# Modulated block with Fourier and convolution mixing, then a sixteen-expert MoE

A Trainium2 kernel in Tile, and a series of changes to it. Each change is traced through the code, then its result is given.

The kernel normalises and modulates `x`, mixes it through convolution, gate and Fourier branches, and stores the residual in `x2_d` and the expert input in `h2_d`. A router picks `CAP` tokens for each of 16 experts by searching for a threshold on the probabilities, 32 or 4 candidates a step. Each expert gathers its tokens, multiplies high and low float32r parts on TensorE into the PSUM tile `y`, scales the result into `ys`, and scatter-adds it to `x2_d`; the last expert instead normalises and writes the output. Weights stream through the `raw` rings: `unit` splits one tile into `whi` and `wlo` halves and calls `fetch` once. Tracked tile dependences and the slots of each tag order the engines and DMAs.

## The inputs

The reference program's inputs, by name, type and shape:

~~~text
x: float32 [1, 1024, 1024]
c: float32 [1, 1024]
w_ada: float32 [1, 1024, 6144]
b_ada: float32 [1, 6144]
g_norm_mix: float32 [1, 1024]
w_in: float32 [1, 1024, 5632]
b_gate: float32 [1, 2048]
w_fourier: float32 [1, 512, 1024]
w_conv: float32 [1, 3, 1024]
w_conv_out: float32 [1, 1024, 1024]
w_o: float32 [1, 1024, 1024]
g_norm_moe: float32 [1, 1024]
w_router: float32 [1, 1024, 16]
b_router: float32 [1, 16]
w_gate_e: float32 [1, 16, 1024, 2048]
w_up_e: float32 [1, 16, 1024, 2048]
w_down_e: float32 [1, 16, 2048, 1024]
g_final: float32 [1024]
~~~

## The kernel

This version passes the check below. Parts that the changes do not touch are left out, as marked.

~~~python
import numpy as np
import concourse.bass as bass
import concourse.tile as tile
from concourse import mybir
F32 = mybir.dt.float32
F32R = mybir.dt.float32r
BF16 = mybir.dt.bfloat16
I32 = mybir.dt.int32
AF = mybir.ActivationFunctionType
OP = mybir.AluOpType
AX = mybir.AxisListType
PSUM = bass.MemoryType.PSUM
P = 128
D = 1024
S = 1024
KD = D // P
ST = S // P
NE = 16
DE = 2048
EPS = 1e-6
CAP = 2 * S // NE
STEPS0 = [(32 * i, 32) for i in range(6)]
STEPS1 = [(192 + 4 * i, 4) for i in range(15)]
NJS = 192 + 60
NRA, NRB, NRC, NWO = 9, 5, 3, 6
NWS = 3
NSH = 7
FIN = ((7, 0), (7, 2), (6, 4), (2, 6))
def host_tables():
    f = {}
    p = np.arange(P)
    f["ident"] = np.eye(P)
    f["ones"] = np.ones((P, P))
    f["tri"] = (p[:, None] < p[None, :]).astype(np.float64)
    f["slot"] = np.broadcast_to(p[None, :] - 999.0, (P, P))
    f["tok"] = np.stack([np.broadcast_to(np.arange(ST)[None, :], (P, ST)),
                         np.broadcast_to(p[:, None], (P, ST))], 2).reshape(P, 2 * ST)
    f["neghalf"] = np.full((P, 2), -0.5)
    f["nmask"] = np.where(p % 64, 1.0, 0.0)[:, None]
    f["alts"] = np.stack([(-1.0) ** p, np.zeros(P)], 1)
    f["one2"] = np.broadcast_to(np.array([[1.0, 0.0]]), (P, 2))
    f["altk"] = np.broadcast_to(((-1.0) ** np.arange(512))[None, :], (P, 512))
    c = np.arange(P)[:, None]
    nrm = 1.0 / np.sqrt(1024.0 * 128.0)
    m = np.arange(66)[None, :]
    ang = 2 * np.pi * ((c * m) % 128) / 128
    f["dfte"] = np.where(m <= 64, np.cos(ang), 0.0) * nrm
    f["dfto"] = (np.sin(ang) * nrm)[:, 0:64]
    seg, col, parts = {}, 0, []
    for k, v in f.items():
        seg[k] = (col, col + v.shape[1])
        col += v.shape[1]
        parts.append(np.asarray(v, np.float32))
    s = np.arange(512)[:, None]
    k = np.arange(512)[None, :]
    ang = 2 * np.pi * ((s * k) % 1024) / 1024
    idx = np.zeros((P, 4), np.int64)
    r = np.arange(64)
    for pr in range(2):
        for h in range(2):
            g = 2 * pr + h
            idx[64 * h + r, 2 * pr] = g * 128 + r
            idx[64 * h + r, 2 * pr + 1] = g * 128 + (128 - r) % 128
    js = [np.arange(1 << b) << (30 - b * (i + 1)) for b, n in ((5, 6), (2, 15)) for i in range(n)]
    idx = np.concatenate([idx, np.broadcast_to(np.concatenate(js)[None, :], (P, NJS))], 1)
    return (seg, np.ascontiguousarray(np.concatenate(parts, 1)),
            np.cos(ang).astype(np.float32), np.sin(ang).astype(np.float32),
            np.ascontiguousarray(idx.astype(np.int32)))
SEG, TF, TCOS, TSIN, TIDX = host_tables()
class Block:
    def __init__(self, tc, io, out, dbg=None):
        self.tc = tc
        self.nc = tc.nc
        self.io = io
        self.out = out
        self.dbg = dbg or {}
    def split(self, hi, lo, src):
        self.nc.scalar.activation(hi, src, AF.Copy)
        self.nc.vector.tensor_tensor(lo, src, hi, op=OP.subtract)
    def seg(self, name):
        a, b = SEG[name]
        return self.io["tf"][:, a:b]
    def mm3(self, outs, lhs, rhs, first=True, last=True):
        nc = self.nc
        lh, ll = lhs
        for n, o in enumerate(outs):
            rh, rl = rhs[n]
            nc.tensor.matmul(o, lhsT=lh, rhs=rh, start=first, stop=False)
        for n, o in enumerate(outs):
            rh, rl = rhs[n]
            nc.tensor.matmul(o, lhsT=lh, rhs=rl, start=False, stop=False)
        for n, o in enumerate(outs):
            rh, rl = rhs[n]
            nc.tensor.matmul(o, lhsT=ll, rhs=rh, start=False, stop=last)
    def ramp(self, pool, tmp):
        nc = self.nc
        io = self.io
        b = self.B
        hf = pool.tile([P, KD, 512], F32, name="hf")
        hg = pool.tile([P, 4, 512], F32, name="hg")
        A = self.cpool.tile([P, KD], F32, name="scale")
        B = self.cpool.tile([P, KD], F32, name="shift")
        def load_x(t):
            x = tmp.tile([P, D], F32, name="x", bufs=4)
            nc.sync.dma_start(out=x, in_=io["x"][0, t * P:(t + 1) * P, :])
            return x
        def norm(x):
            sq = tmp.tile([P, D], BF16, name="sq")
            ss = pool.tile([P, 1], F32, name="ss", bufs=4)
            nc.scalar.activation(sq, x, AF.Square, accum_out=ss)
            rs = self.rstd(pool, ss, "x")
            d = pool.tile([P, P], F32, name="diag", bufs=4)
            nc.vector.tensor_scalar(d, self.ident, rs, None, op0=OP.mult)
            return x, d
        def turn(xs, k):
            ps = self.pss.tile([P, 512], F32, name="sm")
            for i, (x, d) in enumerate(xs):
                nc.tensor.matmul(ps[:, i * P:(i + 1) * P], lhsT=x[:, k * P:(k + 1) * P], rhs=d, start=True, stop=True)
            return ps
        def load_ada(h):
            ws = []
            for k in range(KD):
                w = self.ld.tile([P, 2, 512], F32, name="ld")
                nc.sync.dma_start(out=w, in_=io["w_ada"][0, k * P:(k + 1) * P, 0:2048]
                                  .rearrange("p (a h n) -> p h a n", a=2, h=2)[:, h])
                yield w
        def ada(h):
            acc = tmp.tile([P, 2, 512], F32, name="acc", bufs=2)
            for k, w in enumerate(load_ada(h)):
                if k == 0:
                    nc.vector.tensor_scalar(acc, w, self.cact[:, 0:1], None, op0=OP.mult)
                else:
                    nc.vector.scalar_tensor_tensor(acc, in0=w, scalar=self.cact[:, k:k + 1], in1=acc,
                                                   op0=OP.mult, op1=OP.add)
            return acc
        def modulation(h, acc):
            ps = self.pss.tile([P, 512], F32, name="sm")
            for a in range(2):
                for j in range(4):
                    nc.tensor.matmul(ps[:, 4 * a + j:4 * a + j + 1], lhsT=acc[:, a, j * P:(j + 1) * P],
                                     rhs=self.ones[:, 0:1], start=True, stop=True)
            hs = slice(4 * h, 4 * h + 4)
            nc.vector.tensor_tensor(B[:, hs], ps[:, 0:4], self.bada[:, hs], op=OP.add)
            nc.vector.tensor_tensor(A[:, hs], ps[:, 4:8], self.bada[:, 8 + 4 * h:12 + 4 * h], op=OP.add)
            nc.vector.scalar_tensor_tensor(A[:, hs], in0=A[:, hs], scalar=1.0, in1=self.gmix[:, hs],
                                           op0=OP.add, op1=OP.mult)
        def shape(h, k, q):
            if k % 2:
                nc.scalar.activation(h, h, AF.Identity, scale=A[:, k:k + 1], bias=B[:, k:k + 1])
                nc.scalar.activation(q[0][:, k % 4, :], h, AF.Copy)
            else:
                nc.scalar.activation(q[0][:, k % 4, :], h, AF.Identity, scale=A[:, k:k + 1], bias=B[:, k:k + 1])
                nc.vector.tensor_scalar(h, h, A[:, k:k + 1], B[:, k:k + 1], op0=OP.mult, op1=OP.add)
            nc.vector.tensor_tensor(q[1][:, k % 4, :], h, q[0][:, k % 4, :], op=OP.subtract)
        def halfprod(ps, w, q, first):
            for k in range(4):
                for i, (x, y) in enumerate(((w[0], q[0]), (w[0], q[1]), (w[1], q[0]))):
                    nc.tensor.matmul(ps, lhsT=x[:, k, :], rhs=y[:, k, :], start=first and k == 0 and i == 0,
                                     stop=not first and k == 3 and i == 2)
        def split_w(i, h, a):
            hi = self.wsp.tile([P, 4, P], F32R, name="wh")
            lo = self.wsp.tile([P, 4, P], F32R, name="wl")
            self.split(hi, lo, self.wpair[i][h][:, :, a * P:a * P + P])
            return hi, lo
# ... lines 165 to 179 left out
        pn = [[self.pab.tile([P, 512], F32, name=n) for n in ("pa", "pb", "pc")] for _ in range(2)]
# ... lines 181 to 196 left out
        for k in range(4):
            t1 = self.wsum.tile([P, 512], F32, name="s")
# ... lines 199 to 203 left out
        for k in range(4, 8):
            h22 = pool.tile([P, 512], F32, name="h22")
# ... lines 206 to 216 left out
        pn = [self.pab.tile([P, 512], F32, name=n) for n in ("pa", "pb")]
# ... lines 218 to 222 left out
    def sums(self, hf, hg):
        nc = self.nc
        b = self.B
        for k in range(4):
            t3 = hg[:, k, :]
            self.split(b["t3"][0][:, k, :], b["t3"][1][:, k, :], t3)
            nc.vector.tensor_tensor(hf[:, k, :], t3, hf[:, k, :], op=OP.add)
            self.split(b["t2"][0][:, k, :], b["t2"][1][:, k, :], hf[:, k, :])
            nc.vector.tensor_tensor(hf[:, k + 4, :], hf[:, k + 4, :], hf[:, k, :], op=OP.subtract)
            self.split(b["t4"][0][:, k, :], b["t4"][1][:, k, :], hf[:, k + 4, :])
    def load_pair(self, i, halves=(0, 1)):
        if i >= len(self.pairs):
            return
        nc = self.nc
        c0 = self.pairs[i]
        r = self.wpair.setdefault(i, {})
        for h in halves:
            if h not in r:
                r[h] = self.ld.tile([P, 4, 256], F32, name="ld")
                nc.sync.dma_start(out=r[h], in_=self.io["w_in"][0, 512 * h:512 * h + 512, c0:c0 + 256]
                                  .rearrange("(k p) n -> p k n", p=P))
    def split_pair(self, i):
# ... lines 245 to 249 left out
        def sp(x):
            hi = self.wsp.tile([P, 4, P], F32R, name="wh")
            lo = self.wsp.tile([P, 4, P], F32R, name="wl")
            self.split(hi, lo, x)
            return hi, lo
        def tt(x, y, op):
            o = self.wsum.tile([P, 4, P], F32, name="s")
            nc.vector.tensor_tensor(o, x, y, op=op)
            return o
# ... lines 259 to 266 left out
        yield sp(a22)
    def prod(self, o, a, b, first, last):
        nc = self.nc
        for k in range(4):
            for i, (x, y) in enumerate(((a[0], b[0]), (a[0], b[1]), (a[1], b[0]))):
                nc.tensor.matmul(o, lhsT=x[:, k, :], rhs=y[:, k, :], start=first and k == 0 and i == 0,
                                 stop=last and k == 3 and i == 2, skip_group_check=True)
    def project(self, i, c12, c21, c22):
        nc = self.nc
        w = self.split_pair(i)
        B = self.B
        pa = self.pab.tile([P, 512], F32, name="pa")
        pb = self.pab.tile([P, 512], F32, name="pb")
        pc = self.pab.tile([P, 512], F32, name="pc")
        p1 = self.p15.tile([P, 512], F32, name="p1")
        p5 = self.p15.tile([P, 512], F32, name="p5")
# ... lines 283 to 299 left out
    def fold_u(self, g, p0, p1):
        nc = self.nc
        u1 = self.p15.tile([P, 512], F32, name=("p1", "p5")[g % 2])
        nc.scalar.activation(u1, p1, AF.Copy)
        eo = self.ld.tile([P, D], F32, name="ld")
        nc.vector.tensor_copy(eo[:, 0:1], p0[:, 0:1])
        nc.vector.memset(eo[:, 512:513], 0.0)
        nc.vector.tensor_tensor(eo[:, 1:512], p0[:, 1:512], u1[:, 511:0:-1], op=OP.add)
        nc.vector.tensor_tensor(eo[:, 513:1024], p0[:, 1:512], u1[:, 511:0:-1], op=OP.subtract)
        nc.vector.tensor_copy(self.u512[:, g:g + 1], u1[:, 0:1])
        nc.gpsimd.dma_start(out=self.eo_d[g * P:(g + 1) * P, :], in_=eo)
    def ada_rest(self, pool, q):
        nc = self.nc
        io = self.io
        acc = pool.tile([P, D], F32, name="acc")
# ... lines 315 to 317 left out
        for k in range(KD):
            w = self.ld.tile([P, D], F32, name="ld")
# ... lines 320 to 323 left out
        row = pool.tile([1, D], F32, name="acc")
        for i in range(2):
            ps = self.pss.tile([P, 512], F32, name="sm")
# ... lines 327 to 330 left out
    def conv(self, pool, n, i):
        nc = self.nc
        def pair(i, t, o=0):
            return self.project(i, t[:, 0, 512 + o:1024 + o], t[:, 1, o:512 + o], t[:, 1, 512 + o:1024 + o])
        v = pool.tile([P, 2, S], F32, name="q", bufs=2)
        pa = pair(i, v)
        nc.scalar.activation(v[:, 0, 0:512], pa, AF.Copy)
        cv = pool.tile([P, 2, S + 2], F32, name="cv")
# ... lines 339 to 344 left out
        t = pool.tile([P, 2, S], F32, name="q", bufs=2)
# ... lines 346 to 352 left out
        b = pool.tile([P, 2, S], F32, name="q", bufs=2)
# ... lines 354 to 358 left out
    def gate(self, pool, n, i):
        nc = self.nc
        t = pool.tile([P, 2, S], F32, name="q", bufs=2)
        pa = self.project(i, t[:, 0, 512:1024], t[:, 1, 0:512], t[:, 1, 512:1024])
        nc.scalar.activation(t[:, 0, 0:512], pa, AF.Sigmoid, bias=self.bgate[:, 2 * n:2 * n + 1])
        nc.scalar.activation(t[:, 0, 512:1024], t[:, 0, 512:1024], AF.Sigmoid, bias=self.bgate[:, 2 * n:2 * n + 1])
        nc.scalar.activation(t[:, 1, :], t[:, 1, :], AF.Sigmoid, bias=self.bgate[:, 2 * n + 1:2 * n + 2])
        nc.gpsimd.dma_start(out=self.sg_d[256 * n:256 * n + 256, :].rearrange("(h p) s -> p h s", p=P), in_=t)
    def fourier(self, pool, tmp):
# ... lines 368 to 370 left out
        rf = tmp.tile([P, b - a], F32, name="rf")
        nc.gpsimd.dma_start(out=rf, in_=io["tf"][:, a:b])
        rr = tmp.tile([P, b - a], F32R, name="rr")
        nc.vector.tensor_copy(rr, rf)
        r = {n: rr[:, SEG[n][0] - a:SEG[n][1] - a] for n in ("alts", "one2", "altk")}
        idx = tmp.tile([P, 4], I32, name="fidx")
        nc.gpsimd.dma_start(out=idx, in_=io["ti"][:, 0:4])
        nmask = tmp.tile([P, 1], F32, name="nmask")
# ... lines 379 to 381 left out
        def load_table(n):
            raws[n] = []
            for i in range(2):
                raw = self.ld.tile([P, 2, 512], F32, name="ld")
                nc.sync.dma_start(out=raw, in_=io[n][256 * i:256 * i + 256, :].rearrange("(k p) n -> p k n", p=P))
                raws[n].append(raw)
        for g in range(4):
            eo = self.ld.tile([P, D], F32, name="ld")
# ... lines 390 to 392 left out
        vl = tmp.tile([P, 4, 96], F32, name="vl")
        rl = tmp.tile([1, 96], F32, name="rl")
# ... lines 395 to 397 left out
        def table(n):
            hi = pool.tile([P, 4, 512], F32R, name=n + "hi")
            lo = pool.tile([P, 4, 512], F32R, name=n + "lo")
            for i in range(2):
                self.split(hi[:, 2 * i:2 * i + 2, :], lo[:, 2 * i:2 * i + 2, :], raws[n][i])
            tab[n] = (hi, lo)
        pparts, qparts = [], []
        vs = {}
        def channel(g):
            pr, h = g // 2, g % 2
            if h == 0:
                vs[pr] = ([tmp.tile([P, 4, P], F32R, name="ve" + x, bufs=2) for x in "hl"],
                          [tmp.tile([P, 4, P], F32R, name="vo" + x, bufs=2) for x in "hl"],
                          [tmp.tile([1, P], F32R, name="row" + x, bufs=2) for x in "hl"])
# ... lines 412 to 414 left out
            eo = self.psm.tile([P, 2, 4, P], F32, name="mm")
# ... lines 416 to 421 left out
            rw = self.pss.tile([P, 512], F32, name="sm")
# ... lines 423 to 429 left out
        def posq(pr):
            vo = vs[pr][1]
            q = self.psm.tile([P, S], F32, name="mm")[:, 0:512]
            for st in range(4):
                self.mm3([q], (vo[0][:, st, :], vo[1][:, st, :]), [(tab["sin"][0][:, st, :], tab["sin"][1][:, st, :])],
                         first=(st == 0), last=(st == 3))
            qh = pool.tile([P, 512], F32R, name=f"q{pr}h")
            ql = pool.tile([P, 512], F32R, name=f"q{pr}l")
            self.split(qh, ql, q)
            qparts.append((qh, ql))
# ... lines 440 to 452 left out
        vlr = [tmp.tile([P, 4, 96], F32R, name="vl" + x) for x in "hl"]
        rlr = [tmp.tile([1, 96], F32R, name="rl" + x) for x in "hl"]
# ... lines 455 to 461 left out
        wp = [pool.tile([P, 2, D], F32R, name="cos" + x) for x in ("hi", "lo")]
        wm = [pool.tile([P, 2, D], F32R, name="sin" + x) for x in ("hi", "lo")]
        for pr in range(2):
            fb = []
            for i in range(2):
                x = self.ld.tile([P, D], F32, name="ld")
# ... lines 468 to 471 left out
            w = self.ld.tile([P, D], F32, name="ld")
# ... lines 473 to 476 left out
        wl = self.ld.tile([P, D], F32, name="ld")[0:96, :]
# ... lines 478 to 481 left out
        wls = pool.tile([96, D], F32R, name="wls")
# ... lines 483 to 485 left out
    def load_cv(self, k):
        t = self.ld.tile([P, S], F32, name="ld")
        self.nc.sync.dma_start(out=t, in_=self.cv_d[k * P:(k + 1) * P, :])
        self.split(self.chi[:, k, :], self.clo[:, k, :], t)
    def load_wc(self, j):
        if j >= KD or j in self.wc:
            return
        nc = self.nc
        raw = self.ld.tile([P, KD, P], F32, name="ld")
        nc.sync.dma_start(out=raw, in_=self.io["w_conv_out"][0, :, j * P:(j + 1) * P].rearrange("(k p) n -> p k n", p=P))
        hi = self.wsp.tile([P, KD, P], F32R, name="whi")
        lo = self.wsp.tile([P, KD, P], F32R, name="wlo")
        self.split(hi, lo, raw)
        self.wc[j] = (hi, lo)
    def merge(self, j):
# ... lines 501 to 505 left out
        ps = self.psm.tile([P, S], F32, name="mm")
# ... lines 507 to 511 left out
        sb = self.ld.tile([P, S], F32, name="ld")
        nc.sync.dma_start(out=sb, in_=self.sg_d[D + j * P:D + (j + 1) * P, :])
        sa = self.ld.tile([P, S], F32, name="ld")
        nc.sync.dma_start(out=sa, in_=self.sg_d[js, :])
        nc.vector.tensor_tensor(sb, ps, sb, op=OP.mult)
        pq = self.psm.tile([P, 1024], F32, name="mm")
        ny = self.pss.tile([P, 512], F32, name="sm")
# ... lines 519 to 532 left out
    def merge_out(self, pool, j, js, pq, ny, sa, sb):
        nc = self.nc
        qs = pool.tile([P, 512], F32, name="qs")
        nc.scalar.activation(qs, pq[:, 512:1024], AF.Copy)
        ya = pool.tile([P, S], F32, name="ya")
# ... lines 538 to 544 left out
    def load_wo(self, pool, k):
        raw = pool.tile([P, D], F32, name="ld")
        self.nc.sync.dma_start(out=raw, in_=self.io["w_o"][0, k * P:(k + 1) * P, :])
        self.nc.gpsimd.tensor_tensor(raw, raw, self.gm, op=OP.mult)
        return raw
    def consts(self, pool, tmp):
        nc = self.nc
        self.ident = pool.tile([P, P], F32, name="ident")
        nc.scalar.dma_start(out=self.ident, in_=self.seg("ident"))
        self.vrow = tmp.tile([72, P], F32, name="vrow")
# ... lines 555 to 566 left out
        ps = self.pss.tile([P, 512], F32, name="sm")
        nc.tensor.transpose(ps[:, 0:72], self.vrow, self.ident[0:72, 0:72])
        self.col = pool.tile([P, 72], F32, name="col")
        nc.vector.tensor_copy(self.col, ps[:, 0:72])
        self.cact = pool.tile([P, 8], F32, name="cact")
# ... lines 572 to 574 left out
        for n in ("ones", "neghalf", "dfte", "dfto"):
            a, b = SEG[n]
            t = pool.tile([P, b - a], F32, name=n)
            nc.scalar.dma_start(out=t, in_=self.seg(n))
            setattr(self, n, t)
    def rstd(self, pool, ss, name):
        nc = self.nc
        n = ss.shape[1]
        ms = pool.tile([P, n], F32, name=name + "ms")
        nc.vector.tensor_scalar(ms, ss, 1.0 / D, EPS, op0=OP.mult, op1=OP.add)
        rs = pool.tile([P, n], F32, name=name + "rs", bufs=2)
        nc.gpsimd.tensor_tensor(rs, ms, self.neghalf[:, 0:n], op=OP.pow)
        return rs
    def posdft(self, pool, v, row, cos, r, m, nm):
        nc = self.nc
        mm = self.psm.tile([P, S], F32, name="mm")
# ... lines 591 to 604 left out
        if nm == "l":
            st = pool.tile([96, 514], F32R, name="lst")
# ... lines 607 to 611 left out
        hi = pool.tile([P, 514], F32R, name=nm + "h")
        lo = pool.tile([P, 514], F32R, name=nm + "l")
# ... lines 614 to 616 left out
    def mix_start(self, pool, wpool, woraw, ya, last):
        nc = self.nc
        io = self.io
        def load_z(t, k1=KD):
            ts = slice(t * P, (t + 1) * P)
            zr = self.ld.tile([P, KD, P], F32, name="ld")
            nc.sync.dma_start(out=zr[:, 0:k1, :], in_=self.z_d[0:k1 * P, ts].rearrange("(k p) s -> p k s", p=P))
            return zr
        def split_z(zr, k1=KD):
            z = [pool.tile([P, KD, P], F32R, name="z" + x, bufs=2) for x in "hl"]
            self.split(z[0][:, 0:k1, :], z[1][:, 0:k1, :], zr[:, 0:k1, :])
            return z
        def split_wo(k):
            self.split(self.wo[0][:, k, :], self.wo[1][:, k, :], woraw[k])
        self.wo = [wpool.tile([P, KD, D], F32R, name="wo" + x) for x in "hl"]
        def fill(k, ya):
            for t in range(2):
                self.split(zs[t][0][:, k, :], zs[t][1][:, k, :], ya[:, t * P:t * P + P])
# ... lines 635 to 644 left out
    def mix_out(self, pool):
# ... lines 646 to 648 left out
        def turn(x2):
            xth = pool.tile([P, KD, P], F32R, name="hth")
            xtl = pool.tile([P, KD, P], F32R, name="htl")
            pt = self.psm.tile([P, KD, P], F32, name="mm")
            for hf in range(2):
                hs = slice(4 * hf, 4 * hf + 4)
                for k in range(4 * hf, 4 * hf + 4):
                    nc.tensor.transpose(pt[:, k, :], x2[:, k * P:(k + 1) * P], self.ident)
                self.split(xth[:, hs, :], xtl[:, hs, :], pt[:, hs, :])
            return xth, xtl
        def logits(t, rs, xth, xtl):
            pl = self.pss.tile([P, 512], F32, name="sm")
# ... lines 661 to 665 left out
            lg = pool.tile([P, NE], F32, name="lg", bufs=2)
            nc.vector.scalar_tensor_tensor(lg, in0=pl[:, 0:NE], scalar=rs, in1=rb, op0=OP.mult, op1=OP.add)
            nc.vector.scalar_tensor_tensor(lg, in0=pl[:, NE:2 * NE], scalar=rs, in1=lg, op0=OP.mult, op1=OP.add)
            mx = pool.tile([P, 1], F32, name="mx", bufs=2)
            nc.vector.tensor_reduce(mx, lg, axis=AX.X, op=OP.max)
            nc.vector.tensor_scalar(lg, lg, mx, None, op0=OP.subtract)
            se = pool.tile([P, 1], F32, name="se", bufs=2)
# ... lines 673 to 676 left out
        for t in range(ST):
            ts = slice(t * P, (t + 1) * P)
            zh, zl = zs.pop(0)
            x2 = self.ld.tile([P, D], F32, name="ld")
            nc.sync.dma_start(out=x2, in_=io["x"][0, ts, :])
            if t == 0:
                sf = pool.tile([P, D], F32, name="sf")
                nc.sync.dma_start(out=sf, in_=self.mod_d[0:1, 1024:2048].partition_broadcast(P))
                a2 = pool.tile([P, D], F32, name="a2")
                nc.sync.dma_start(out=a2, in_=self.mod_d[0:1, 2048:3072].partition_broadcast(P))
                gn = pool.tile([P, D], F32, name="h2")
                nc.sync.dma_start(out=gn, in_=io["g_norm_moe"].partition_broadcast(P))
                nc.vector.scalar_tensor_tensor(a2, in0=a2, scalar=1.0, in1=gn, op0=OP.add, op1=OP.mult)
            if t == 1:
                vr = pool.tile([24, P], F32, name="vr")
                nc.sync.dma_start(out=vr[0:16, :], in_=self.mod_d[:, 1024:3072].rearrange("o (a b) -> (o a) b", b=P))
                nc.sync.dma_start(out=vr[16:24, :], in_=io["g_norm_moe"].rearrange("o (a b) -> (o a) b", b=P))
                wrf = pool.tile([P, KD, NE], F32, name="wrf")
                nc.sync.dma_start(out=wrf, in_=io["w_router"][0].rearrange("(k p) e -> p k e", p=P))
                rb = pool.tile([P, NE], F32, name="rb")
                nc.sync.dma_start(out=rb, in_=io["b_router"].partition_broadcast(P))
                pv = self.pss.tile([P, 512], F32, name="sm")
                nc.tensor.transpose(pv[:, 0:24], vr, self.ident[0:24, 0:24])
                vc = pool.tile([P, 24], F32, name="vc")
# ... lines 701 to 703 left out
                wsf = pool.tile([P, KD, NE], F32, name="wsf")
                nc.vector.tensor_tensor(wsf, wrf, vc[:, 0:8, None].to_broadcast([P, KD, NE]), op=OP.mult)
                nc.vector.tensor_tensor(wrf, wrf, vc[:, 16:24, None].to_broadcast([P, KD, NE]), op=OP.mult)
                wr = pool.tile([P, KD, 2 * NE], F32R, name="wr")
                self.split(wr[:, :, 0:NE], wr[:, :, NE:], wrf)
                pv = self.pss.tile([P, 512], F32, name="sm")
# ... lines 710 to 714 left out
            ps = self.psm.tile([P, D], F32, name="mm")
            for k in range(KD):
                if k == 6 and prev is not None:
                    logits(t - 1, prev[1], *turn(prev[0]))
                self.mm3([ps[:, 0:512], ps[:, 512:1024]], (zh[:, k, :], zl[:, k, :]),
                         [(self.wo[0][:, k, n:n + 512], self.wo[1][:, k, n:n + 512]) for n in (0, 512)],
                         first=(k == 0), last=(k == KD - 1))
            h2 = pool.tile([P, D], F32, name="h2")
            ss = pool.tile([P, 2], F32, name="ss2", bufs=2)
# ... lines 724 to 728 left out
            for i in range(2):
                cs = slice(512 * i, 512 * i + 512)
                nc.scalar.activation(h2[:, cs], x2[:, cs], AF.Square, accum_out=ss[:, i:i + 1])
            eng = nc.sync if t == ST - 1 else nc.gpsimd
            self.afterld = eng.dma_start(out=self.x2_d[ts, :], in_=x2).ins
            nc.vector.tensor_tensor(ss[:, 0:1], ss[:, 0:1], ss[:, 1:2], op=OP.add)
            rs = self.rstd(pool, ss[:, 0:1], "y")
            if t == ST - 1:
                logits(t, rs, *xt)
            for i in range(2):
# ... lines 739 to 741 left out
                nc.vector.tensor_tensor(h2[:, cs], h2[:, cs], sf[:, cs], op=OP.add)
            nc.gpsimd.dma_start(out=self.h2_d[ts, :], in_=h2)
            prev = (x2, rs)
    def router_consts(self, pool):
        nc = self.nc
        self.js = pool.tile([P, NJS], I32, name="js")
        nc.sync.dma_start(out=self.js, in_=self.io["ti"][:, 4:4 + NJS])
        self.pos = pool.tile([P, ST, NE], F32, name="pos")
        self.v5 = pool.tile([P, ST, NE, 5], BF16, name="v5")
        tk = self.tok.rearrange("p (t a) -> p t a", a=2)
        nc.vector.tensor_copy(self.v5[:, :, :, 0:2], tk[:, :, None, :].to_broadcast([P, ST, NE, 2]))
    def weights3(self, pool, e0, e1):
        nc = self.nc
        res = self.prob[:, :, e0:e1]
        for i in range(3):
            dst = self.v5[:, :, e0:e1, 2 + i]
            nc.vector.tensor_copy(dst, res)
            if i < 2:
                nres = pool.tile([P, ST, e1 - e0], F32, name=f"res{i}_{e0}")
                nc.vector.tensor_tensor(nres, res, dst, op=OP.subtract)
                res = nres
    def router(self, pool, e0, e1, steps):
# ... lines 764 to 767 left out
        base = pool.tile([P, ne, 1], F32, name="base" + tg)
        nc.vector.memset(base, 0.0)
        for col, J in steps:
            cand = pool.tile([P, ne, J], I32, name="cand" + tg)
# ... lines 772 to 774 left out
            mask = pool.tile([P, ST, ne, J], BF16, name="mask" + tg)
# ... lines 776 to 778 left out
            ps = self.ptp.tile([P, 512], F32, name="tp")
# ... lines 780 to 783 left out
            ok = pool.tile([P, ne, J], F32, name="ok" + tg)
            nc.vector.scalar_tensor_tensor(ok, in0=ps[:, 0:J * ne].rearrange("p (e j) -> p e j", j=J),
                                           scalar=CAP - 0.5, in1=cf, op0=OP.is_ge, op1=OP.mult)
            base = pool.tile([P, ne, 1], F32, name="base2" + tg)
            nc.vector.tensor_reduce(base, ok, axis=AX.X, op=OP.max)
        ge = pool.tile([P, ST, 2, ne], BF16, name="ge" + tg)
        tb = base.rearrange("p e o -> p o e")
# ... lines 791 to 794 left out
        for d in (1, 2, 4):
            nx = pool.tile([P, ST, 2 * ne], BF16, name=f"ec{d}" + tg)
# ... lines 797 to 800 left out
        ps = self.ptp.tile([P, 512], F32, name="tp")
# ... lines 802 to 805 left out
        pn = self.ptp.tile([P, 512], F32, name="tp")
# ... lines 807 to 809 left out
        ng = pool.tile([P, 1, ne], F32, name="ng" + tg)
        nc.vector.tensor_scalar(ng[:, 0, :], pn[:, 0:ne], -999.0, None, op0=OP.add)
        pos = self.pos[:, :, e0:e1]
        po2 = pool.tile([P, ST, ne], F32, name="po2" + tg)
# ... lines 814 to 819 left out
    def route_rest(self, pool):
        yield from self.router(pool, 1, 2, STEPS0)
        self.weights3(pool, 1, NE)
        yield from self.router(pool, 2, NE, STEPS1)
    def pick(self, pool, e):
        nc = self.nc
        oh = pool.tile([P, ST, P], BF16, name="oh")
        nc.vector.tensor_tensor(oh, self.pos[:, :, e:e + 1].to_broadcast([P, ST, P]),
                                self.slot[:, None, :].to_broadcast([P, ST, P]), op=OP.is_equal)
        ps = self.ptp.tile([P, 512], F32, name="tp")
        for t in range(ST):
            nc.tensor.matmul(ps[:, 0:5], lhsT=oh[:, t, :], rhs=self.v5[:, t, e, :], start=(t == 0), stop=(t == ST - 1))
        idx = pool.tile([P, 1], I32, name="idx", bufs=3)
        r5 = pool.tile([P, 5], F32, name="r5", bufs=2)
        nc.vector.tensor_copy(r5, ps[:, 0:5])
        nc.vector.scalar_tensor_tensor(idx, in0=r5[:, 0:1], scalar=float(P), in1=r5[:, 1:2], op0=OP.mult, op1=OP.add)
        val = pool.tile([P, 1], F32, name="val", bufs=3)
        self.after = nc.vector.tensor_reduce(val, r5[:, 2:5], axis=AX.X, op=OP.add).ins
        xg = pool.tile([P, D], F32, name="xg")
        self.gather = nc.gpsimd.indirect_dma_start(
            out=xg, out_offset=None, in_=self.h2_d, in_offset=bass.IndirectOffsetOnAxis(ap=idx[:, 0:1], axis=0)).ins
        return idx, val, xg
    def turn(self, pool, idx, val, xg):
        nc = self.nc
        xh = pool.tile([P, KD, P], F32R, name="xh")
        xl = pool.tile([P, KD, P], F32R, name="xl")
        for hf in range(2):
            pt = self.ptp.tile([P, 4, P], F32, name="tp")
            for k in range(4):
                nc.tensor.transpose(pt[:, k, :], xg[:, (4 * hf + k) * P:(4 * hf + k + 1) * P], self.ident)
            self.split(xh[:, 4 * hf:4 * hf + 4, :], xl[:, 4 * hf:4 * hf + 4, :], pt)
        return idx, val, xh, xl
    def fetch(self, eng=None):
        eng = eng or self.nc.sync
# ... lines 854 to 858 left out
        raw = p.tile([P, 2048], F32, name="raw")
        assert name or self.scattered
        k = (r1 - r0) // P
        src = self.io[name][0, e] if name else self.x2_d
        eng.dma_start(out=raw.rearrange("p (k n) -> p k n", k=k),
                      in_=src[r0:r1, c0:c1].rearrange("(k p) n -> p k n", p=P))
        self.units.append((None if name else r0 // P, raw))
        self.nfetch += 1
    def unit(self, rows):
        row, raw = self.units.pop(0)
        while row is not None:
            self.rows.append((row, raw))
            row, raw = self.units.pop(0)
        nc = self.nc
        for i in range(2):
            hi = self.wsp.tile([P, 1024], F32R, name="whi")
            lo = self.wsp.tile([P, 1024], F32R, name="wlo")
            src = raw[:, 1024 * i:1024 * i + 1024]
            if self.npop < NWS:
                nc.scalar.activation(hi, src, AF.Copy)
                nc.gpsimd.tensor_tensor(lo, src, hi, op=OP.subtract)
            else:
                self.split(hi, lo, src)
            self.npop += 1
            if i:
                if self.npop <= NWS:
                    with self.tc.issue_after(self.gather):
                        self.fetch(nc.gpsimd)
                else:
                    self.fetch()
            yield hi.rearrange("p (k n) -> p k n", k=rows // 2), lo.rearrange("p (k n) -> p k n", k=rows // 2)
    def expert(self, pool, e, picked, side):
        nc = self.nc
        idx, val, xh, xl = picked
        last = e == NE - 1
        hs = {}
        ht = {}
        self.rows = []
        y = self.py.tile([P, D], F32, name="y")
        def up(fc, name):
            ps = self.pau.tile([P, 512], F32, name=name)
            k = 0
            for b in range(2):
                for j, (wh, wl) in enumerate(self.unit(4)):
                    if j == 0 or self.ranked < 2:
                        next(side, None)
                    for i in range(2):
                        self.mm3x(ps, (xh[:, k, :], xl[:, k, :]), (wh[:, i, :], wl[:, i, :]), k == 0, k == KD - 1)
                        k += 1
            return ps
        def put(fc):
            pt = self.ptp.tile([P, 4, P], F32, name="tp")
            h = hs.pop(fc)
            for i in range(4):
                nc.tensor.transpose(pt[:, i, :], h[:, i * P:(i + 1) * P], self.ident)
            hh = pool.tile([P, 4, P], F32R, name="hth", bufs=2)
            hl = pool.tile([P, 4, P], F32R, name="htl", bufs=2)
            self.split(hh, hl, pt)
            ht[fc] = (hh, hl)
        def down(fc, b):
            for i, (wh, wl) in enumerate(self.unit(2)):
                if i == 0:
                    next(side, None)
                f = 4 * fc + 2 * b + i
                self.mm3([y[:, 0:512], y[:, 512:1024]], [t[:, 2 * b + i, :] for t in ht[fc]],
                         [(wh[:, 0, n:n + 512], wl[:, 0, n:n + 512]) for n in (0, 512)],
                         first=(f == 0), last=(f == 15))
        if last:
            self.gl = pool.tile([P, D], F32, name="ys")
            nc.gpsimd.dma_start(out=self.gl, in_=self.io["g_final"].rearrange("(o d) -> o d", o=1)
                                .partition_broadcast(P))
        for fc in range(4):
            pa = up(fc, "a")
            if fc:
                put(fc - 1)
            pu = up(fc, "u")
            h = pool.tile([P, 512], F32, name="h", bufs=2)
            nc.scalar.activation(h, pa, AF.Silu)
            nc.vector.tensor_tensor(h, pu, h, op=OP.mult)
            hs[fc] = h
            if fc == 1:
                if last:
                    xg = pool.tile([P, D], F32, name="xg")
                    nc.gpsimd.indirect_dma_start(out=xg, out_offset=None, in_=self.x2_d,
                                                 in_offset=bass.IndirectOffsetOnAxis(ap=idx[:, 0:1], axis=0))
                else:
                    while self.ranked < e + 2:
                        next(side, None)
                    with self.tc.issue_after(self.after):
                        nxt = self.pick(pool, e + 1)
            if fc:
                down(fc - 1, 0)
                if fc == 3:
                    put(3)
                down(fc - 1, 1)
        down(3, 0)
        if not last:
            nxt = self.turn(pool, *nxt)
        if not last:
            down(3, 1)
            ys = pool.tile([P, D], F32, name="ys")
            nc.vector.scalar_tensor_tensor(ys, in0=y, scalar=val, in1=self.gf, op0=OP.mult, op1=OP.mult)
            nc.gpsimd.indirect_dma_start(out=self.x2_d, out_offset=bass.IndirectOffsetOnAxis(ap=idx[:, 0:1], axis=0),
                                         in_=ys, in_offset=None, compute_op=OP.add)
            self.scattered = e == NE - 2
            return nxt
        w = list(self.unit(2))
        ends = []
        for r in self.rows:
            ends.append(self.final(pool, *r))
            if len(ends) > 1:
                ends.pop(0)()
        ends.pop(0)()
        ss = pool.tile([P, 2], F32, name="sse")
        for n in range(2):
# ... lines 974 to 976 left out
            h = pool.tile([P, 512], F32, name="h", bufs=2)
            nc.vector.scalar_tensor_tensor(h, in0=y[:, cs], scalar=val, in1=self.gf[:, cs], op0=OP.mult, op1=OP.mult)
            nc.vector.tensor_tensor(xg[:, cs], xg[:, cs], h, op=OP.add)
            nc.scalar.activation(h, xg[:, cs], AF.Square, accum_out=ss[:, n:n + 1])
        nc.vector.tensor_tensor(ss[:, 0:1], ss[:, 0:1], ss[:, 1:2], op=OP.add)
        rs = self.rstd(pool, ss[:, 0:1], "e")
        nc.vector.scalar_tensor_tensor(xg, in0=xg, scalar=rs, in1=self.gl, op0=OP.mult, op1=OP.mult)
        nc.gpsimd.indirect_dma_start(out=self.out[0], out_offset=bass.IndirectOffsetOnAxis(ap=idx[:, 0:1], axis=0),
                                     in_=xg, in_offset=None)
    def mm3x(self, o, lhs, rhs, first, last):
        nc = self.nc
        nc.tensor.matmul(o, lhsT=lhs[0], rhs=rhs[0], start=first, stop=False)
        nc.tensor.matmul(o, lhsT=lhs[1], rhs=rhs[0], start=False, stop=False)
        nc.tensor.matmul(o, lhsT=lhs[0], rhs=rhs[1], start=False, stop=last)
    def final(self, pool, t, x):
        nc = self.nc
        x = x.rearrange("p (a d) -> p a d", a=2)
        ss = pool.tile([P, 2], F32, name="ss3", bufs=2)
        for a in range(2):
            sq = pool.tile([P, D], BF16, name="oh")
            nc.scalar.activation(sq, x[:, a, :], AF.Square, accum_out=ss[:, a:a + 1])
        rs = self.rstd(pool, ss, "f")
        nc.vector.scalar_tensor_tensor(x[:, 0, :], in0=x[:, 0, :], scalar=rs[:, 0:1], in1=self.gl,
                                       op0=OP.mult, op1=OP.mult)
        nc.scalar.activation(x[:, 1, :], x[:, 1, :], AF.Copy, scale=rs[:, 1:2])
        def end():
            nc.gpsimd.tensor_tensor(x[:, 1, :], x[:, 1, :], self.gl, op=OP.mult)
            nc.sync.dma_start(out=self.out[0, t * P:(t + 2) * P, :].rearrange("(a p) d -> p a d", p=P), in_=x)
        return end
    def run(self):
# ... lines 1007 to 1011 left out
        self.mod_d = tc.dram_tile([1, 4096], F32, name="mod_d")
        self.x2_d = tc.dram_tile([S, D], F32, name="x2_d")
        self.h2_d = tc.dram_tile([S, D], F32, name="h2_d")
        def pool(name, side="left", bufs=1, **kw):
            g = tc.tile_pool(name=name, bufs=bufs, side=side, reuse_waits="tile", **kw)
            return g, g.__enter__()
        def close(*gs):
            for g in gs:
                g.__exit__(None, None, None)
        gconst, self.cpool = pool("const")
        self.prob = self.cpool.tile([P, ST, NE], F32, name="prob")
        self.u512 = self.cpool.tile([P, 4], F32, name="u512")
        gpab, self.pab = pool("pab", bufs=2, space=PSUM)
        gpss, self.pss = pool("pss", bufs=2, space=PSUM)
        gld, self.ld = pool("ld", "right", bufs=6)
        gset, bset = pool("bset", "right")
        self.B = {n: [bset.tile([P, 4, 512], F32R, name=n + x) for x in "hl"]
                  for n in ("11", "21", "22", "t1", "t4")}
        gwsp, self.wsp = pool("wsp", bufs=6)
        gwsum, self.wsum = pool("wsum", bufs=3)
        gp15, self.p15 = pool("p15")
# ... lines 1033 to 1037 left out
        gr, r = pool("ramp")
        gr2, r2 = pool("ramp2", "right")
        self.consts(self.cpool, r2)
        hf, hg = self.ramp(r, r2)
        close(gr2)
        gset2, bset2 = pool("bset2", "right")
        for n in ("t2", "t3"):
            self.B[n] = [bset2.tile([P, 4, 512], F32R, name=n + x) for x in "hl"]
# ... lines 1046 to 1050 left out
        for n in range(8):
# ... lines 1052 to 1055 left out
            for _ in range(n % 2):
                for _ in ar:
                    pass
        close(ga, gp15, gwsum, gwsp, gset2, gset, gpss, gpab)
        gpsm, self.psm = pool("psm", bufs=3, space=PSUM)
        gpss, self.pss = pool("pss2", bufs=2, space=PSUM)
        gcv, cv = pool("cvp", "right")
        self.chi = cv.tile([P, KD, S], F32R, name="chi")
        self.clo = cv.tile([P, KD, S], F32R, name="clo")
        gfb, fb = pool("fourb", "right")
        gwsp, self.wsp = pool("wsp2", "right", bufs=2)
        gfa, fa = pool("foura")
        self.wc = {}
        self.fourier(fb, fa)
        close(gfa)
        gm, m = pool("merge")
        gor, wor = pool("worw", bufs=NWO)
        woraw = []
        for j in range(KD):
            mg = self.merge(j)
            if j == 5:
                self.gm = m.tile([P, D], F32, name="gm")
                nc.sync.dma_start(out=self.gm, in_=self.mod_d[0:1, 0:1024].partition_broadcast(P))
                woraw = [self.load_wo(wor, k) for k in range(NWO)]
            if j < KD - 1:
                ya = self.merge_out(m, j, *mg)
        close(gwsp, gfb, gcv)
        gwo, wo = pool("wo", "right")
        gmo, mo = pool("mixo", "right")
        self.ulist = []
        for e in range(NE):
            dn = [("w_down_e", e, 256 * b, 256 * b + 256, 0, D) for b in range(8)]
            for f in range(4):
# ... lines 1089 to 1093 left out
        for i, t in FIN:
            self.ulist.insert(len(self.ulist) - i, (None, NE - 1, P * t, P * t + 256, 0, D))
        self.nfetch, self.npop, self.units = 0, 0, []
        def last():
            return self.merge_out(m, KD - 1, *mg)
        self.mix_start(mo, wo, woraw, ya, last)
        close(gor, gm)
        gc, p = pool("moec")
        self.onesb = p.tile([P, P], BF16, name="onesb")
        nc.vector.memset(self.onesb, 1.0)
        self.trib = p.tile([P, P], BF16, name="trib")
        nc.gpsimd.dma_start(out=self.trib, in_=self.seg("tri"))
        for n in ("slot", "tok"):
            a, b = SEG[n]
            t = p.tile([P, b - a], F32, name=n)
            nc.sync.dma_start(out=t, in_=self.seg(n))
            setattr(self, n, t)
        self.router_consts(p)
        graw, raw = pool("rawa", bufs=NRA)
        self.mix_out(mo)
        self.ring = [raw] * NRA
        for _ in range(NRA):
            self.fetch()
        close(gmo, gwo, gld, gpss, gpsm)
        gptp, self.ptp = pool("ptp", bufs=2, space=PSUM)
        gpau, self.pau = pool("pau", bufs=2, space=PSUM)
        gpy, self.py = pool("py", space=PSUM)
        gwsp, self.wsp = pool("mwsp", "right", bufs=NWS)
        grawb, rawb = pool("rawb", "right", bufs=NRB)
        grawc, rawc = pool("rawc", "right", bufs=NRC)
        self.ring = [raw] * NRA + [rawb] * NRB + [rawc] * NRC
        with tc.issue_after(self.afterld):
            for _ in range(NRB):
                self.fetch()
        gmp, mp = pool("moe")
        self.gf = mp.tile([P, D], F32, name="gf")
        nc.sync.dma_start(out=self.gf, in_=self.mod_d[0:1, 3072:4096].partition_broadcast(P))
        for _ in self.router(mp, 0, 1, STEPS0):
            pass
# ... lines 1133 to 1135 left out
        with tc.issue_after(self.gather):
            for _ in range(NRC):
                self.fetch(nc.gpsimd)
        with tc.issue_after(self.after):
            side = self.route_rest(mp)
            for _ in range(NSH):
                next(side)
        picked = self.turn(mp, *picked)
        for e in range(NE):
            picked = self.expert(mp, e, picked, side)
        close(grawc, grawb, gwsp, gmp, graw, gc, gpy, gpau, gptp, gconst)
_INS = ["x", "c", "w_ada", "b_ada", "g_norm_mix", "w_in", "b_gate", "w_fourier", "w_conv", "w_conv_out", "w_o",
        "g_norm_moe", "w_router", "b_router", "w_gate_e", "w_up_e", "w_down_e", "g_final"]
_TABLES = {"tf": TF, "cos": TCOS, "sin": TSIN, "ti": TIDX}
def kernel(**inputs):
# ... lines 1151 to 1154 left out
    for name in _INS + list(_TABLES):
        a = np.ascontiguousarray(inputs[name] if name in inputs else _TABLES[name])
        arrays[f"in_{name}_dram"] = a
        io[name] = nc.dram_tensor(f"in_{name}_dram", a.shape, mybir.dt.from_np(a.dtype), kind="ExternalInput").ap()
    out = nc.dram_tensor("out_0_dram", (1, S, D), F32, kind="ExternalOutput").ap()
# ... lines 1160 to 1164 left out
~~~

## The check

Each version is built for the chip and then run in the instruction-level simulator with its race detector on. The run must end, and the outputs must be finite and agree with the reference within bounds. A version can fail by a data race (a PSUM bank conflict among them), a semaphore race, a deadlock, NaN or inf, wrong values, a read of memory that it has not written, or a refusal by the build. The simulator fills memory that was never written with NaN and refuses most reads of bytes that still belong to an earlier tile. Tile gives a tile its slot at its first write; tiles of one tag take their slots in the order in which the code first writes them, while other ready work may be reordered; a deadlock over slots is found when the kernel is built.

## Change 1, to the kernel above

~~~diff
--- before.py
+++ after.py
@@ -22,8 +22,8 @@
 STEPS0 = [(32 * i, 32) for i in range(6)]
 STEPS1 = [(192 + 4 * i, 4) for i in range(15)]
 NJS = 192 + 60
-NRA, NRB, NRC, NWO = 9, 5, 3, 6
-NWS = 3
+NRA, NRB, NRC, NWO = 8, 4, 2, 6
+NWS, NWB = 3, 6
 NSH = 7
 FIN = ((7, 0), (7, 2), (6, 4), (2, 6))
 def host_tables():
@@ -905,6 +905,8 @@
                     for i in range(2):
                         self.mm3x(ps, (xh[:, k, :], xl[:, k, :]), (wh[:, i, :], wl[:, i, :]), k == 0, k == KD - 1)
                         k += 1
+                if self.left:
+                    self.left.pop()()
             return ps
         def put(fc):
             pt = self.ptp.tile([P, 4, P], F32, name="tp")
@@ -923,12 +925,12 @@
                 self.mm3([y[:, 0:512], y[:, 512:1024]], [t[:, 2 * b + i, :] for t in ht[fc]],
                          [(wh[:, 0, n:n + 512], wl[:, 0, n:n + 512]) for n in (0, 512)],
                          first=(f == 0), last=(f == 15))
-        if last:
-            self.gl = pool.tile([P, D], F32, name="ys")
-            nc.gpsimd.dma_start(out=self.gl, in_=self.io["g_final"].rearrange("(o d) -> o d", o=1)
-                                .partition_broadcast(P))
         for fc in range(4):
             pa = up(fc, "a")
+            if last and fc == 0:
+                self.gl = pool.tile([P, D], F32, name="ys")
+                nc.gpsimd.dma_start(out=self.gl, in_=self.io["g_final"].rearrange("(o d) -> o d", o=1)
+                                    .partition_broadcast(P))
             if fc:
                 put(fc - 1)
             pu = up(fc, "u")
@@ -1118,7 +1120,7 @@
         gptp, self.ptp = pool("ptp", bufs=2, space=PSUM)
         gpau, self.pau = pool("pau", bufs=2, space=PSUM)
         gpy, self.py = pool("py", space=PSUM)
-        gwsp, self.wsp = pool("mwsp", "right", bufs=NWS)
+        gwsp, self.wsp = pool("mwsp", "right", bufs=NWB)
         grawb, rawb = pool("rawb", "right", bufs=NRB)
         grawc, rawc = pool("rawc", "right", bufs=NRC)
         self.ring = [raw] * NRA + [rawb] * NRB + [rawc] * NRC
@@ -1141,6 +1143,7 @@
             for _ in range(NSH):
                 next(side)
         picked = self.turn(mp, *picked)
+        self.left = []
         for e in range(NE):
             picked = self.expert(mp, e, picked, side)
         close(grawc, grawb, gwsp, gmp, graw, gc, gpy, gpau, gptp, gconst)
~~~

The change shortens the three raw rings, gives `mwsp` six buffers through `NWB`, loads `self.gl` after the last expert's first `up`, and adds a `self.left` list that stays empty. Two things are to be checked: whether the `raw` tiles held in `self.rows` leave every `fetch` in the shorter `self.ring` a slot, and whether `self.gl` takes the `ys` slot after its last reader and before `final`.

Each expert pops 16 weight units in `up` and 8 for the down product, so there are 16 × 24 = 384 weight units. `FIN` inserts 4 row entries, the first at index 377 of 388. The rings hold 8 + 4 + 2 = 14 tiles, and a unit calls `fetch` once, after both halves of its tile are split, so unit n fetches entry 14 + n. Entry 387, the last, is fetched by unit 373. Rows enter `self.rows` only from unit 377 on, when no fetch needs a slot. In SBUF the rings give back 3 × 8 KiB per partition, and `mwsp` takes 2 tags × 3 × 4 KiB, the same amount.

Tag `ys` has one slot. With `self.left` empty, expert 14 writes its `ys` and scatters from it inside its own call, before expert 15 is traced. That scatter needs expert 14's `y`, `val` and `idx`, `self.gf` and the earlier writes of `x2_d`, and no tile of expert 15, so it completes and frees the slot. `self.gl` is then loaded at `fc == 0`, while `final` and the tail read it after the `fc` loop, behind the load.

Verdict: it passes the check.

Result: the version passed the check.

## Change 2, on top of change 1

~~~diff
--- before.py
+++ after.py
@@ -958,11 +958,14 @@
             nxt = self.turn(pool, *nxt)
         if not last:
             down(3, 1)
-            ys = pool.tile([P, D], F32, name="ys")
-            nc.vector.scalar_tensor_tensor(ys, in0=y, scalar=val, in1=self.gf, op0=OP.mult, op1=OP.mult)
-            nc.gpsimd.indirect_dma_start(out=self.x2_d, out_offset=bass.IndirectOffsetOnAxis(ap=idx[:, 0:1], axis=0),
-                                         in_=ys, in_offset=None, compute_op=OP.add)
-            self.scattered = e == NE - 2
+            def add():
+                ys = pool.tile([P, D], F32, name="ys")
+                nc.vector.scalar_tensor_tensor(ys, in0=y, scalar=val, in1=self.gf, op0=OP.mult, op1=OP.mult)
+                nc.gpsimd.indirect_dma_start(out=self.x2_d,
+                                             out_offset=bass.IndirectOffsetOnAxis(ap=idx[:, 0:1], axis=0),
+                                             in_=ys, in_offset=None, compute_op=OP.add)
+                self.scattered = e == NE - 2
+            self.left.append(add)
             return nxt
         w = list(self.unit(2))
         ends = []
@@ -1120,7 +1123,7 @@
         gptp, self.ptp = pool("ptp", bufs=2, space=PSUM)
         gpau, self.pau = pool("pau", bufs=2, space=PSUM)
         gpy, self.py = pool("py", space=PSUM)
-        gwsp, self.wsp = pool("mwsp", "right", bufs=NWB)
+        gwsp, self.wsp = pool("mwsp", "right", bufs=NWS)
         grawb, rawb = pool("rawb", "right", bufs=NRB)
         grawc, rawc = pool("rawc", "right", bufs=NRC)
         self.ring = [raw] * NRA + [rawb] * NRB + [rawc] * NRC
~~~

The change wraps each expert's scaling and scatter-add in `add`, which the next expert's first `up` runs from `self.left`, and returns `mwsp` to `NWS` buffers. Two things are to be checked: whether `add` reads the old `y` before the next expert first writes that slot, and whether `self.scattered` is set before any `fetch` of `self.x2_d` rows is reached.

`add` runs in `up` after the unit of `b == 0`, so the next expert runs it during `up(0, "a")`. The new `y` gets its slot only at its first write, the matmuls of `down(0, 0)` at `fc == 1`. In code order the multiply that reads the old `y` therefore precedes the write that needs the slot, and it waits on nothing that the new `y` produces. `idx` and `val` have 3 buffers each, enough for the deferred expert, the current one and the one picked at `fc == 1`.

Expert 15 begins with unit 15 × 24 = 360. With 14 ring tiles that unit fetches entry 374, a weight entry; then `add` of expert 14 sets `self.scattered`. The first row entry is 377, fetched by unit 363, so the assertion holds and the read of `self.x2_d` is traced behind the scatter. The gather of `xg` at `fc == 1` follows it too.

The single `ys` slot serves that deferred `ys` first and `self.gl` second, since `self.gl` is loaded after `up(0, "a")` returns. Returning `mwsp` to 3 buffers frees 24 KiB per partition and restores the count of the kernel above, which passed.

Verdict: it passes the check.

Result: the version passed the check.

## Change 3, to the kernel above

~~~diff
--- before.py
+++ after.py
@@ -923,12 +923,12 @@
                 self.mm3([y[:, 0:512], y[:, 512:1024]], [t[:, 2 * b + i, :] for t in ht[fc]],
                          [(wh[:, 0, n:n + 512], wl[:, 0, n:n + 512]) for n in (0, 512)],
                          first=(f == 0), last=(f == 15))
-        if last:
-            self.gl = pool.tile([P, D], F32, name="ys")
-            nc.gpsimd.dma_start(out=self.gl, in_=self.io["g_final"].rearrange("(o d) -> o d", o=1)
-                                .partition_broadcast(P))
         for fc in range(4):
             pa = up(fc, "a")
+            if last and fc == 0:
+                self.gl = pool.tile([P, D], F32, name="ys")
+                nc.gpsimd.dma_start(out=self.gl, in_=self.io["g_final"].rearrange("(o d) -> o d", o=1)
+                                    .partition_broadcast(P))
             if fc:
                 put(fc - 1)
             pu = up(fc, "u")
~~~

The change moves the last expert's load of `g_final` into `self.gl` from before the `fc` loop to just after its first `up`. Two things are to be checked: whether the `ys` slot is free of expert `NE - 2`'s scatter when `self.gl` is first written, and whether every read of `self.gl`, in `final` and in the tail, comes after the moved load.

The tag `ys` lives in pool `moe`, which gives it one buffer. Expert `NE - 2` allocates its `ys` after `down(3, 1)`, writes it with the multiply of `y`, `val` and `self.gf`, and reads it in the scatter-add, all before its call returns. The last expert's call is traced after that, and the moved load comes one `up` later still. First writes of the tag are thus that `ys`, then `self.gl`. The scatter waits on expert 14's own products and on no tile of expert 15, so it finishes and gives up the slot. The load must wait for that release, which the DMA's completion signals, so it cannot overwrite bytes still being sent.

`self.gl` has three readers: the multiply in `final`, the multiply in its `end`, and the last `scalar_tensor_tensor` of the tail. `final` is called only over `self.rows` after `w = list(self.unit(2))`, and the tail follows it. Both stand behind the whole `fc` loop, while the load sits in its pass `fc == 0`. Every read finds the attribute set and depends on the load.

Verdict: it passes the check.

Result: the version passed the check.

## Change 4, on top of change 2

~~~diff
--- before.py
+++ after.py
@@ -925,12 +925,12 @@
                 self.mm3([y[:, 0:512], y[:, 512:1024]], [t[:, 2 * b + i, :] for t in ht[fc]],
                          [(wh[:, 0, n:n + 512], wl[:, 0, n:n + 512]) for n in (0, 512)],
                          first=(f == 0), last=(f == 15))
+        for _ in range(1 if last else 0):
+            self.gl = pool.tile([P, D], F32, name="ys")
+            nc.gpsimd.dma_start(out=self.gl, in_=self.io["g_final"].rearrange("(o d) -> o d", o=1)
+                                .partition_broadcast(P))
         for fc in range(4):
             pa = up(fc, "a")
-            if last and fc == 0:
-                self.gl = pool.tile([P, D], F32, name="ys")
-                nc.gpsimd.dma_start(out=self.gl, in_=self.io["g_final"].rearrange("(o d) -> o d", o=1)
-                                    .partition_broadcast(P))
             if fc:
                 put(fc - 1)
             pu = up(fc, "u")
@@ -1123,7 +1123,7 @@
         gptp, self.ptp = pool("ptp", bufs=2, space=PSUM)
         gpau, self.pau = pool("pau", bufs=2, space=PSUM)
         gpy, self.py = pool("py", space=PSUM)
-        gwsp, self.wsp = pool("mwsp", "right", bufs=NWS)
+        gwsp, self.wsp = pool("mwsp", "right", bufs=NWB)
         grawb, rawb = pool("rawb", "right", bufs=NRB)
         grawc, rawc = pool("rawc", "right", bufs=NRC)
         self.ring = [raw] * NRA + [rawb] * NRB + [rawc] * NRC
~~~

The change moves the load of `self.gl` back before the last expert's `fc` loop, while `add` stays deferred through `self.left`, and gives `mwsp` `NWB` buffers. Two things are to be checked: whether the larger `mwsp` fits in SBUF beside `rawb`, `rawc` and `moe`, and whether the first writes of `self.gl` and of the deferred `ys` come in an order that their one slot can serve.

A `whi` or `wlo` buffer is 4 KiB per partition and a `raw` buffer 8 KiB. `mwsp` with 6 buffers takes 2 × 6 × 4 = 48 KiB, and the 14 ring tiles 112 KiB, 160 KiB together. The kernel above spends 24 + 136 KiB, the same, so space is not the fault.

Tag `ys` has one slot. In expert 15 the load of `self.gl` is traced before the `fc` loop, while expert 14's `add` runs inside `up(0, "a")`. First writes go in code order, so `self.gl` takes the slot and keeps it until its readers, `final` and the tail, are done. `add`'s multiply into `ys` must wait for that slot. It is also the last reader of expert 14's `y`, and `py` has one buffer, so `down(0, 0)` cannot begin expert 15's `y`. The tail's `xg` needs that `y` before it can read `self.gl`, and the circle closes.

Behind it, `down(0, 0)`, `down(0, 1)` and `down(1, 0)` hold all 6 `whi` buffers, and `fc` 0 and 1 hold both `hth` buffers. The build deadlocks.

Verdict: it deadlocks.

Result: the version deadlocked.

~~~text
DeadlockException: Deadlock detected!
Tile ys_15984 (needed by I-15985, InstTensorScalarPtr from kernel.py::963) is waiting for a slot of tag 'ys' (without tag= or offset=, a tile's tag is its name) of pool 'moe' (bufs=1); all of that tag's slots are held by ys_15959.
Tile y_15958 (needed by I-16169, InstMatmult from kernel.py::88) is waiting for a slot of tag 'y' (without tag= or offset=, a tile's tag is its name) of pool 'py' (bufs=1); all of that tag's slots are held by y_15331.
Tile whi_16331 (needed by I-16333, InstActivation from kernel.py::78) is waiting for a slot of tag 'whi' (without tag= or offset=, a tile's tag is its name) of pool 'mwsp' (bufs=6); all of that tag's slots are held by whi_16165, whi_16175, whi_16187, whi_16197, whi_16311, whi_16321.
[cut]
~~~
